# A change to a kernel

A Trainium2 kernel in raw Bass. Each change is traced through the code before it is run; then its result is given, and at the end why.

## The inputs

From the reference program:

~~~python
D_MODEL = 1024
BATCH = 1
SEQ = 256
DEPTH = 2
N_MIXERS = 4
F32 = jnp.float32
ROPE_THETA = 10000.0
DEEPNORM_ALPHA = (2.0 * DEPTH) ** 0.25
DEEPNORM_BETA = (8.0 * DEPTH) ** -0.25
LN_EPS = 1e-5
NEG_INF = -1e30
D_FF = ((8 * D_MODEL + 3 * 256 - 1) // (3 * 256)) * 256
RWKV_HEAD_DIM = 64
RWKV_HEADS = D_MODEL // RWKV_HEAD_DIM
RWKV_LORA_DECAY = 64
RWKV_LORA_ICLR = 64
RWKV_LORA_GATE = 128
RWKV_GN_EPS = 64e-5
GDN_HEAD_DIM = 128
GDN_HEADS = D_MODEL // GDN_HEAD_DIM
GDN_CONV = 4
GDN_CHUNK = 64
GDN_QKV = 3 * GDN_HEADS * GDN_HEAD_DIM
GDN_PROJ = 4 * GDN_HEADS * GDN_HEAD_DIM + 2 * GDN_HEADS
DIFF_HEADS = 8
DIFF_HEAD_DIM = D_MODEL // (2 * DIFF_HEADS)
ATTN_Q_BLOCK = 128
SWA_HEAD_DIM = 64
SWA_Q_HEADS = D_MODEL // SWA_HEAD_DIM
SWA_KV_HEADS = SWA_Q_HEADS // 8
SWA_WINDOW = 128
SWA_QKV = (SWA_Q_HEADS + 2 * SWA_KV_HEADS) * SWA_HEAD_DIM
N_META = 16
BLOCK = 128
SSD_HEADS = 8
SSD_HEAD_DIM = 64
SSD_D = SSD_HEADS * SSD_HEAD_DIM
SSD_GROUPS = 2
SSD_STATE = 64
def setup_inputs(seed=0):
    out = dict(first_inputs(seed))
    for name, value in second_inputs(seed + 1).items():
        if name != "x":
            out[name + "_2"] = value
    return out
def setup_inputs(seed=0):
    import zlib
    import numpy as np
    out = dict(_drawn_inputs(seed))
    spreads = {}
    factors = {'rwkv_w1': 8.0,
     'rwkv_w2': 8.0,
     'rwkv_a0': 5.752,
     'rwkv_k_k': 4.178,
     'rwkv_gn_g': 8.0,
     'rwkv_gn_b': 8.0,
     'gdn_norm_g': 8.0,
     'conv_b_2': 6.205,
     'd_skip_2': 8.0,
     'ssd_norm_g_2': 7.804,
     'fox_f_b_2': 27.984,
     'mla_q_norm_g_2': 8.0,
     'mla_kv_norm_g_2': 8.0}
    for name, (base, spread) in spreads.items():
        noise = np.random.default_rng([zlib.crc32(name.encode()), seed]).standard_normal(out[name].shape)
        drawn = base * np.exp(spread * noise) if base else spread * noise
        out[name] = jnp.asarray(drawn.astype(out[name].dtype))
    for name, factor in factors.items():
        out[name] = (out[name] * factor).astype(out[name].dtype)
    return out
~~~

## The kernel

This version passes the check below. Parts that the changes do not touch are left out, as marked.

~~~python
from contextlib import ExitStack
import numpy as np
import concourse.bass as bass
from concourse import mybir
ALU = mybir.AluOpType
ACT = mybir.ActivationFunctionType
F32 = mybir.dt.float32
F32R = mybir.dt.float32r
AX_X = mybir.AxisListType.X
P = 128
D = 1024
DT = D // P
SEQ = 256
# ... lines 14 to 20 left out
RING = 5
HIGHS = 3
# ... lines 23 to 25 left out
DECAY_SCALE = float(np.exp(-0.5))
# ... lines 27 to 32 stand in the diff
def _dense(name, layer, n_tiles, k_tiles):
# ... lines 34 to 93 left out
def param_columns():
    cols, at = {}, 0
    def add(name, n):
        nonlocal at
        cols[name] = at
        at += n
# ... lines 100 to 125 left out
def constants():
    parts, cols, at = [], {}, 0
    def add(name, a):
        nonlocal at
        a = np.asarray(a, np.float32)
        full = np.zeros((P, a.shape[1]), np.float32)
        full[: a.shape[0]] = a
        cols[name] = at
        at += a.shape[1]
        parts.append(full)
    i = np.arange(P)
# ... lines 137 to 145 stand in the diff
    lv = [(r // 2 ** (l + 1) == c // 2 ** (l + 1)) & (r // 2**l % 2 == 1) & (c // 2**l % 2 == 0) for l in range(7)]
    add("level0T", lv[0].T)
    for l in range(1, 7):
# ... lines 149 to 155 stand in the diff
    add("hsel8", np.concatenate([np.repeat(np.arange(8)[None, :] == j, P, 0) for j in range(8)], 1))
    add("reset64", np.broadcast_to((np.arange(SEQ) % 64 != 0)[None, :], (P, SEQ)))
    add("half", np.stack([i < 64, i >= 64], 1))
# ... lines 159 to 169 stand in the diff
        self.sent, self.taken, self.last = {}, {}, None
    def sig(self, sem):
        self.sent[sem] = self.sent.get(sem, 0) + 1
        self.last = (sem, self.sent[sem])
        return sem
    def nth(self, sem, n=1):
        self.taken[sem] = self.taken.get(sem, 0) + n
        return self.taken[sem]
def first_and_second_block(nc, stream, ada, params, consts, xin, cin, meta, out):
# ... lines 179 to 182 left out
    CC, _ = constants()
    nv, na, ng = nc.vector, nc.scalar, nc.gpsimd
    with ExitStack() as ctx:
        def sb(name, shape):
            return ctx.enter_context(nc.sbuf_tensor(name, shape, F32))
        def sem(name):
            return ctx.enter_context(nc.semaphore(name))
# ... lines 190 to 200 left out
        arena = over("arena", [P, SLOTS, DT, TALL], F32, arena_at)
# ... lines 202 to 206 left out
        con = sb("con", [P, CC["_n"]])
# ... lines 208 to 213 left out
        small = sb("small", [P, 3, TALL])
        silu_t = sb("silu_t", [P, 2, TALL])
        XX = sb("XX", [P, 4, 2, P])
        ZZ = sb("ZZ", [P, 4, P])
        TOK = sb("TOK", [P, 2, 3, P])
        AZ = sb("AZ", [P, 2, 2, P])
        PP = sb("PP", [P, 4, P])
# ... lines 221 to 226 stand in the diff
        slab_used = sem("slab_used")
        inputs_loaded, cond_loaded, consts_loaded = sem("inputs_loaded"), sem("cond_loaded"), sem("consts_loaded")
        ada_loaded = [sem(f"ada_loaded{n}") for n in range(HIGHS)]
        ada_used, first_piece, later_piece = sem("ada_used"), sem("first_piece"), sem("later_piece")
        piece_summed, ada_scaled = sem("piece_summed"), sem("ada_scaled")
# ... lines 232 to 237 left out
        vstep, astep, pool_step = sem("vector_step"), sem("scalar_step"), sem("pool_step")
        full = {r: [sem(f"bank{b}_full_for_{r}") for b in range(BANKS)] for r in ("vector", "scalar")}
        full_for_vector, full_for_scalar = full["vector"], full["scalar"]
        free = {r: [sem(f"bank{b}_free_by_{r}") for b in range(BANKS)] for r in ("vector", "scalar")}
# ... lines 242 to 246 left out
        square_added, base_ready, sums_ready = sem("square_added"), sem("residual_base_ready"), sem("base_sums_ready")
        shift_ready, shift_squared = sem("shift_ready"), sem("shift_squared")
        var_ready, std_ready = sem("var_ready"), sem("std_ready")
        normed, input_high_ready = sem("normed"), sem("input_high_ready")
        lerp_ready, lerp_used = sem("lerp_ready"), sem("lerp_used")
# ... lines 252 to 257 stand in the diff
        def square_sums(T):
# ... lines 259 to 261 left out
        def tl(i, j, T=SEQ, t0=0):
            return arena[:, i, j, t0:t0 + T]
        def pc(name, j=0, rows=P, width=1):
            return par[0:rows, PC[name] + j:PC[name] + j + width]
        def cm(name, w=P, off=0, rows=P, r0=0):
            return con[r0:rows, CC[name] + off:CC[name] + off + w]
        ident = cm("ident")
# ... lines 269 to 277 left out
        flat = lambda s, a, b: arena[:, s].rearrange("p j t -> p (j t)")[:, a:b]
# ... lines 279 to 284 left out
        MV = flat(3, 4 * TALL, 4 * TALL + 768).rearrange("p (n f) -> p n f", n=3)
        CB = flat(9, 0, 864).rearrange("p (g f) -> p g f", g=2)
        PKT = XX[:, :, :, :].rearrange("p a b f -> p (a b f)")[:, 0:864].rearrange("p (n f) -> p n f", n=2)
        def prob(h):
            return arena[:, 2, 4:7] if h % 2 else prob_even
# ... lines 290 to 295 stand in the diff
        block = ctx.enter_context(nc.Block())
        @block.sync
        def _(sp):
# ... lines 299 to 307 left out
            sp.dma_start(cond[:, :], cin).then_inc(cond_loaded, 16)
            for a in range(HIGHS):
                ada_slab(a)
            for dst, src in ((par[:, :], params), (arena[:, XAS, :, META:TALL], xin), (arena[:, US, :, 0:META], meta)):
                sp.dma_start(dst, src).then_inc(inputs_loaded, 16)
# ... lines 313 to 327 stand in the diff
                js = slice(4 * half, 4 * half + 4)
                sp.wait_ge(output_ready, 4 * half + 4)
                sp.dma_start(out[:, js], arena[:, US, js, META:TALL]).then_inc(stored, 16)
            sp.wait_ge(stored, 32)
        @block.tensor
        def _(eng):
            pe = Counts()
            prev = [None] * BANKS
            at, owed, given_back = [0], [], [0]
            def freed(b):
                r = prev[b] or "vector"
                n = pe.nth(free[r][b], 1 if prev[b] else 0)
                prev[b] = None
                return free[r][b], n
            def mm(o, l, r, start=True, stop_=True, hold=False):
                ins = nc.tensor.matmul(o, l, r, start=start, stop=stop_, skip_group_check=True)
                if owed and not hold:
                    ins.then_inc(owed.pop(0), 1)
                return ins
            def transpose_to(o, x, rows=P, hold=False):
                ins = nc.tensor.transpose(o, x, con[0:rows, CC["ident"]:CC["ident"] + rows])
                if owed and not hold:
                    ins.then_inc(owed.pop(0), 1)
                return ins
            def closing(b, reader):
                prev[b] = reader
                return full[reader][b]
            def told(b, reader):
                return full[reader][b]
# ... lines 357 to 517 left out
            def inverse(levels):
# ... lines 519 to 537 left out
            def sum_piece(n, b, ready):
                eng.wait_ge(ready, pe.nth(ready))
                eng.wait_ge(*freed(b))
                for f in range(DT):
                    m = mm(bank[b][:, f:f + 1], acc[:, n % 2, P * f:P * f + P], one[:, :], True, True, hold=f == 7)
                    if f == 7:
                        m.then_inc(piece_summed, 1)
                prev[b] = "vector"
# ... lines 546 to 549 left out
            B4 = [0, 1, 2, 3]
# ... lines 551 to 569 left out
            for n in range(8):
# ... lines 571 to 573 left out
                mm(bank[b][:, 0:SEQ], wk[0:64, :], small[0:64, 0, 0:SEQ], True, True, hold=True).then_inc(closing(b, "scalar"), 1)
                eng.wait_ge(*freed(b + 1))
# ... lines 576 to 581 stand in the diff
            eng.wait_ge(a2p, pe.nth(a2p))
            project("g2", 0, 8, 1, lambda k: small[:, 1, 0:SEQ], SEQ, B4, "scalar", final=True)
            left(PROJ_SLABS)
            eng.wait_ge(consts_loaded, 16)
# ... lines 586 to 588 left out
# ... lines 589 to 692 stand in the diff
            spread(small[0:16, 0, 0:SEQ], "hselT", 16, B4, told)
# ... lines 694 to 696 left out
            spread(small[0:16, 2, 0:SEQ], "hselT", 16, B4)
# ... lines 698 to 703 stand in the diff
            norm(SEQ)
            first_four("gdn", [("gdn_in", 0, n) for n in range(4)], SEQ, [told(b, "vector") for b in B4])
            prev[0:4] = ["scalar"] * 4
# ... lines 707 to 975 left out
        def _(eng):
# ... lines 977 to 1001 left out
            def scaled(a_slab):
                at = a_slab % HIGHS
                eng.wait_ge(ada_loaded[at], 16 * (a_slab // HIGHS + 1))
                for half in range(2):
                    k = 2 * (a_slab % PIECE_SLABS) + half
                    piece = a_slab // PIECE_SLABS
                    to = ada_ring[:, at, half] if k else acc[:, piece % 2]
                    if k == 0:
                        eng.wait_ge(piece_summed, piece - 1)
                    act(to, ada_ring[:, at, half], ACT.Copy, scale=cond[:, k:k + 1]).then_inc(a.sig(ada_scaled), 1)
# ... lines 1012 to 1039 left out
            def copies(n_tiles, banks, dst, func=ACT.Copy, T=SEQ, last=None, **kw):
                for n in range(n_tiles):
                    b = banks[n % len(banks)]
                    eng.wait_ge(full_for_scalar[b], a.nth(full_for_scalar[b]))
                    act(dst(n), bank[b][:, 0:T], func, **{k: v(n) for k, v in kw.items()}).then_inc(a.sig(last if last and n == n_tiles - 1 else free["scalar"][b]), 1)
# ... lines 1045 to 1047 left out
            B4 = [0, 1, 2, 3]
# ... lines 1049 to 1053 left out
            for n in range(8):
                for half, dst in ((0, 5), (1, 6)):
                    b = 2 * (n % 2) + half
                    eng.wait_ge(full_for_scalar[b], a.nth(full_for_scalar[b]))
                    act(tl(dst, n), bank[b][:, 0:SEQ], ACT.Sigmoid, bias=pc("a0" if half else "w0", n)).then_inc(a.sig(free["scalar"][b]), 1)
            for n in range(8):
                b = B4[n % 4]
# ... lines 1061 to 1067 stand in the diff
            eng.wait_ge(consts_loaded, 16)
            eng.wait_ge(v2a, a.nth(v2a))
            act(slot(9)[:, :, 0:SEQ], slot(2)[:, :, 0:SEQ], ACT.Square).then_inc(a.sig(a2p), 1)
# ... lines 1071 to 1101 stand in the diff
            act(slot(3)[:, :, 0:SEQ], slot(5)[:, :, 0:SEQ], ACT.Square).then_inc(a.sig(a2p), 1)
            eng.wait_ge(v2a, a.nth(v2a))
            act(small[0:16, 2, 0:SEQ], small[0:16, 2, 0:SEQ], ACT.Sqrt).then_inc(a.sig(a2v), 1)
            eng.wait_ge(ada_used, ADA_SLABS)
# ... lines 1106 to 1261 left out
        def _(eng):
            v = Counts()
            def over_tiles(ap, n, T):
                return ap.unsqueeze(1).to_broadcast([P, n, T])
# ... lines 1266 to 1373 left out
            def inverse(levels):
                for l in range(1, levels):
# ... lines 1376 to 1379 left out
                    for p in range(2):
                        eng.wait_ge(full_for_vector[2 + p], v.nth(full_for_vector[2 + p]))
                        first = 0 if l < levels - 1 else 1
# ... lines 1383 to 1385 left out
            def modulation(n, b):
                i, q = PIECES[n]
                at = slice(8 * q, 8 * q + 8)
                eng.wait_ge(piece_summed, n + 1)
                nv.tensor_tensor(mods[:, i, at], bank[b][:, 0:DT], pc(f"ada_b{i}", 8 * q, width=DT), ALU.add).then_inc(v.sig(free["vector"][b]), 1)
                eng.wait_ge(*v.last)
                nv.tensor_scalar(mod1[:, i, at], mods[:, i, at], 1.0, None, ALU.add).then_inc(v.sig(vstep), 1)
# ... lines 1393 to 1442 left out
            eng.wait_ge(lerp_used, v.nth(lerp_used))
# ... lines 1444 to 1449 stand in the diff
            eng.wait_ge(*v.last)
            eng.wait_ge(consts_loaded, 16)
            eng.wait_ge(a2v, v.nth(a2v))
            S = lambda i: slot(i)[:, :, 0:SEQ]
# ... lines 1454 to 1469 left out
            def pair(b, w_=512):
                return bank[b][:, 0:w_].rearrange("p (n f) -> p n f", n=2)
# ... lines 1472 to 1482 left out
            nv.scalar_tensor_tensor(out=S(5), in0=S(2), scalar=-1.0, in1=S(5), op0=ALU.mult, op1=ALU.mult).then_inc(v.sig(vstep), 1)
            nv.tensor_tensor(S(2), S(2), S(6), ALU.mult).then_inc(v.sig(vstep), 1)
            eng.wait_ge(*v.last)
            eng.wait_ge(a2v, v.nth(a2v))
# ... lines 1487 to 1530 stand in the diff
                shift, scale = mods[:, l, 8 * q:8 * q + 8], mod1[:, l, 8 * q + 8:8 * q + 16]
                nv.tensor_tensor(lnc[:, n, 0], g, scale, ALU.mult).then_inc(v.sig(vstep), 1)
                nv.tensor_tensor(lnc[:, n, 1], b, scale, ALU.mult).then_inc(v.sig(vstep), 1)
# ... lines 1534 to 1557 stand in the diff
                nv.tensor_tensor(tl(5, j)[:, 64:256], tl(5, j)[:, 64:256], bank[b][:, 64:256], ALU.add).then_inc(v.sig(v2p), 1)
            eng.wait_ge(*v.last)
            for q in range(4):
                eng.wait_ge(full_for_vector[q], v.nth(full_for_vector[q]))
                nv.tensor_tensor(two(5, q), two(5, q), pair(q), ALU.subtract).then_inc(v.sig(v2a), 1)
# ... lines 1563 to 1613 left out
            def decay_rows():
                softplus(8, SEQ)
                R = lambda n: arena[0:8, 9, n, 0:SEQ]
                nv.tensor_scalar(R(6), R(7), cols[0:8, 48:49], -1.0, ALU.mult, ALU.mult).then_inc(v.sig(vstep), 1)
                eng.wait_ge(*v.last)
# ... lines 1619 to 1624 stand in the diff
# ... lines 1625 to 1659 left out
                nv.tensor_tensor(XX[:, :, 1], GM[:, :, 0:P], over_tiles(cm("level0T"), 4, P), ALU.mult).then_inc(v.sig(vstep), 1)
# ... lines 1661 to 1857 left out
    def padded(a, rows=P, width=P):
# ... lines 1859 to 1894 left out
    for at, (name, layer, n, k) in enumerate(m):
# ... lines 1896 to 1902 left out
        piece = x["ada_w"][i][:, D * q:D * q + D].reshape(PIECE_SLABS, 2, P, D)
# ... lines 1904 to 1906 left out
    cols = param_columns()
# ... lines 1908 to 1960 left out
~~~

## The check

Each version is built for the chip and then run in the instruction-level simulator with its race detector on. The run must end, and the outputs must be finite and agree with the reference within bounds. A version can fail by a data race, a semaphore race, a deadlock, NaN or inf, wrong values, a read of memory that it has not written, or a refusal by the build. The simulator fills memory that was never written with NaN and refuses most reads of bytes that still belong to an earlier tile. The race detector takes semaphore waits and drains, with what follows from them, as order. Queue order serves between TensorE's matmuls and transposes, except in the row-tile case below; on another engine it does not order a compute instruction's write after an earlier compute instruction's read, whatever the distance. It also counts as data races, when nothing orders them, two engines on one PSUM bank and 32-partition quadrant, reads included; two matmuls from different row tiles of one tiling mode into one bank and quadrant; and two Pool instructions in which different Q7 cores both read or both write the same 16 partitions, the cores being counted from each operand's start partition. A wait on an engine's compute instruction covers its earlier compute instructions. Most reads of SBUF or PSUM bytes last written under another tensor's name are refused, padding included.

## Change 1, to the kernel above

~~~diff
--- before.py
+++ after.py
@@ -27,6 +27,7 @@
 BANKS = 8
 PIECES = [(0, 1), (0, 0)] + [(0, q) for q in range(2, 6)] + [(1, q) for q in range(6)]
 FIRST = 2
+PROJECTION_PIECES = 3
 PIECE_SLABS = 4
 ADA_SLABS = len(PIECES) * PIECE_SLABS
 PROJ_SLABS = 14
@@ -137,9 +138,6 @@
     r, c = i[:, None], i[None, :]
     add("ident", r == c)
     add("ones", np.ones((P, P)))
-    chunk = r // 64 == c // 64
-    add("strict64", (r < c) & chunk)
-    add("incl64", (r <= c) & chunk)
     add("nstrict", -1.0 * (r < c))
     add("later_neg", NEG * (r > c))
     add("key_neg", NEG * (c > r))
@@ -149,7 +147,6 @@
         add(f"level{l}", lv[l])
     add("hsel", np.concatenate([(np.arange(16)[None, :] == 2 * j + r // 64) for j in range(8)], 1))
     add("hselT", np.concatenate([(np.arange(16)[:, None] == 2 * j + c // 64) for j in range(8)], 1))
-    add("sel12", np.concatenate([np.repeat(np.arange(12)[:, None] == h, P, 1) for h in range(12)], 1))
     add("mean", np.full((P, P), 1.0 / D))
     add("half_mean", np.full((P, P), 2.0 / D))
     add("sign12", np.where(np.arange(12) < 8, 1.0, -1.0)[:, None])
@@ -159,11 +156,21 @@
     add("half_fox", 64.0**-0.5 * np.stack([i < 64, i >= 64], 1))
     add("half_mla", 96.0**-0.5 * np.stack([i < 64, i >= 64], 1))
     add("quarter_mla", 96.0**-0.5 * np.stack([i // 32 == q for q in range(4)], 1))
+    cols["_late"] = at
+    add("sel12", np.concatenate([np.repeat(np.arange(12)[:, None] == h, P, 1) for h in range(12)], 1))
     freq = (10000.0 ** (-np.arange(0, 32, 2, dtype=np.float32) / 32)).astype(np.float32)
     ang = (freq[i % 16][:, None] * np.arange(TALL, dtype=np.float32)[None, :]).astype(np.float32)
     add("cos", np.cos(ang))
     add("sin", np.sin(ang) * np.where(i % 32 < 16, -1.0, 1.0)[:, None])
     cols["_n"] = at
+    s64, t64 = r % 64, np.arange(64)[None, :]
+    add("before64", s64 < t64)
+    add("until64", s64 <= t64)
+    add("first64", lv[0].T[s64[:, 0], 0:64])
+    for l in range(1, 6):
+        add(f"merge64_{l}", lv[l][s64[:, 0], 0:64])
+    add("ident64", s64 == t64)
+    cols["_all"] = at
     return cols, np.concatenate(parts, 1)
 class Counts:
     def __init__(self):
@@ -221,6 +228,7 @@
         cols = sb("cols", [P, 64])
         TC = sb("TC", [P, 3, 24])[:, :, :]
         prob_even = sb("prob_even", [P, 3, TALL])[:, :, :]
+        masks = prob_even.rearrange("p a t -> p (a t)")[:, 0:CC["_all"] - CC["_n"]]
         WL = sb("WL", [P, DT, 4])[:, :, :]
         bank = [ctx.enter_context(nc.psum_tensor(f"bank{b}", [P, 512], F32)) for b in range(BANKS)]
         slab_loaded = [sem(f"slab_loaded{s}") for s in range(RING)]
@@ -252,6 +260,14 @@
         v2p, a2p = sem("vector_result_for_tensor"), sem("scalar_result_for_tensor")
         v2a, a2v = sem("vector_result_for_scalar"), sem("scalar_result_for_vector")
         p2v = sem("tensor_done_for_vector")
+        masks_loaded, late_loaded = sem("compact_masks_loaded"), sem("late_constants_loaded")
+        scratch_done = sem("late_region_free")
+        unit_ready = [sem(f"unit_triangle_ready{g}") for g in range(2)]
+        turned_ready = [sem(f"turned_ready{g}") for g in range(2)]
+        middle_ready = [sem(f"middle_factor_ready{g}") for g in range(2)]
+        inverse_step = [sem(f"inverse_step{g}") for g in range(2)]
+        sides_ready, solved_ready = sem("solve_sides_ready"), sem("solved_ready")
+        state_ready = sem("chunk_state_ready")
         XAS, US = 0, 1
         def x_sums(half, T):
             return acc[:, 0, TALL * half:TALL * half + T]
@@ -290,6 +306,21 @@
         def decay_col(i, h, sn):
             return TC[0:sn, i, 12 + h:13 + h]
         GM = arena[:, 3].rearrange("p j t -> p (j t)")[:, 0:2048].rearrange("p (u f) -> p u f", u=4)
+        def mask64(name, w=64):
+            return masks[:, CC[name] - CC["_n"]:CC[name] - CC["_n"] + w]
+        GRAM = flat(3, 0, 2048).rearrange("p (g e c s f) -> p g e c s f", g=2, e=2, c=2, s=2)
+        XR = XX.rearrange("p a b f -> p (a b f)").rearrange("p (g e c x f) -> p g e c x f", g=2, e=2, c=2, x=2)
+        ZR = ZZ.rearrange("p a f -> p (a f)").rearrange("p (g u f) -> p g u f", g=2, u=4)
+        late = con[:, CC["_late"]:CC["_n"]]
+        TOKENS = (TOK, late[:, 0:768].rearrange("p (c n f) -> p c n f", c=2, n=3))
+        SIDES = (AZ, late[:, 768:1280].rearrange("p (c e f) -> p c e f", c=2, e=2))
+        SOLVED = (PP.rearrange("p (c e) f -> p c e f", c=2), late[:, 1280:1792].rearrange("p (c e f) -> p c e f", c=2, e=2))
+        FACTOR_BANKS = ((4, 5), (2, 3))
+        CHUNK_BANKS = ((6, 7), (4, 5))
+        def tokens_of(tau, cc):
+            return slice(P * tau + 64 * cc, P * tau + 64 * cc + 64)
+        def half_rows(h):
+            return slice(64 * h, 64 * h + 64)
         def xview(T):
             return TALL - T
         norm_of = {"mixer": 0, "ffn": 1}
@@ -313,15 +344,18 @@
             for a in range(HIGHS, FIRST * PIECE_SLABS):
                 ada_slab(a)
             slab(0)
-            sp.dma_start(con[:, :], consts).then_inc(consts_loaded, 16)
+            sp.dma_start(con[:, 0:CC["_late"]], consts[:, 0:CC["_late"]]).then_inc(consts_loaded, 16)
+            sp.dma_start(masks, consts[:, CC["_n"]:CC["_all"]]).then_inc(masks_loaded, 16)
             for s in range(1, RING):
                 slab(s)
             for s in range(RING, PROJ_SLABS + RING):
                 slab(s)
-                if s - RING < FIRST * PIECE_SLABS:
+                if s - RING < PROJECTION_PIECES * PIECE_SLABS:
                     ada_slab(FIRST * PIECE_SLABS + s - RING)
-            for a in range(2 * FIRST * PIECE_SLABS, ADA_SLABS):
+            for a in range((FIRST + PROJECTION_PIECES) * PIECE_SLABS, ADA_SLABS):
                 ada_slab(a)
+            sp.wait_ge(scratch_done, 1)
+            sp.dma_start(late, consts[:, CC["_late"]:CC["_n"]]).then_inc(late_loaded, 16)
             for s in range(PROJ_SLABS + RING, slabs):
                 slab(s)
             for half in range(2):
@@ -576,6 +610,7 @@
                 mm(bank[b + 1][:, 0:SEQ], wk[64:128, :], small[64:128, 0, 0:SEQ], True, True, hold=True).then_inc(closing(b + 1, "scalar"), 1)
             project("rwkv_r", 0, 8, 8, L[1], SEQ, B4, "scalar", ready=lerp_ready)
             owed.append(lerp_used)
+            sum_piece(FIRST, 6, later_piece)
             project("rwkv_v", 0, 8, 8, L[0], SEQ, B4, "scalar", ready=lerp_ready)
             owed.append(lerp_used)
             project("g1", 0, 1, 8, L[1], SEQ, [4], "scalar", ready=lerp_ready, final=True)
@@ -589,104 +624,182 @@
             row_sums(3, 5, "scalar", "hsel", 16)
             eng.wait_ge(v2p, pe.nth(v2p))
             spread(small[0:16, 2, 0:SEQ], "hselT", 16, B4)
-            for j in range(DT):
-                if j == 0:
-                    sum_piece(FIRST, 0, later_piece)
-                if j == 0:
-                    eng.wait_ge(v2p, pe.nth(v2p))
+            eng.wait_ge(masks_loaded, 16)
+            for g in range(2):
+                eng.wait_ge(*freed(g))
+                for u in range(4):
+                    mm(bank[g][:, 256 + 64 * u:256 + 64 * u + 64], ident, mask64("ident64"), True, True)
+            def turn_tokens(g, j):
                 for tau in range(2):
-                    ts = slice(P * tau, P * tau + P)
                     b = 4 + tau
                     eng.wait_ge(*freed(b))
                     for n, s in enumerate((8, 4, 6, 5)):
-                        m = transpose_to(bank[b][:, P * n:P * n + P], arena[:, s, j, ts], hold=n == 3)
+                        m = transpose_to(bank[b][:, P * n:P * n + P], arena[:, s, j, P * tau:P * tau + P], hold=n == 3)
                         if n == 3:
-                            m.then_inc(told(b, "scalar"), 1)
+                            m.then_inc(closing(b, "scalar"), 1)
+            def grams(g, j):
+                for b in (6, 7):
+                    eng.wait_ge(*freed(b))
+                for tau in range(2):
+                    for src in range(2):
+                        for cc in range(2):
+                            for e in range(2):
+                                ts, rows, o = tokens_of(tau, cc), half_rows(e), 256 * tau + P * src
+                                last = tau and src and cc
+                                m = mm(bank[6 + e][half_rows(cc), o:o + P], arena[rows, (6, 4)[src], j, ts],
+                                       arena[rows, 5:8:2, j, ts], True, True, hold=last)
+                                if last:
+                                    m.then_inc(closing(6 + e, "vector"), 1)
+            def turn_unit(g):
+                eng.wait_ge(unit_ready[g], pe.nth(unit_ready[g]))
                 for u in range(4):
-                    tau, e = u // 2, u % 2
-                    ts = slice(P * tau, P * tau + P)
-                    b = 6 + e
+                    for cc in range(2):
+                        rows = half_rows(cc)
+                        last = u == 3 and cc
+                        m = mm(bank[g][rows, 64 * u:64 * u + 64], XR[rows, g, u // 2, u % 2, 1], ident[rows, rows], True,
+                               True, hold=last)
+                        if last:
+                            m.then_inc(told(g, "scalar"), 1)
+            def middle(g, l):
+                if l == 1:
+                    eng.wait_ge(turned_ready[g], pe.nth(turned_ready[g]))
+                else:
+                    eng.wait_ge(inverse_step[g], pe.nth(inverse_step[g]))
+                for u in range(4):
+                    for cc in range(2):
+                        rows = half_rows(cc)
+                        last = u == 3 and cc
+                        m = mm(bank[g][rows, 64 * u:64 * u + 64], GRAM[rows, g, u // 2, u % 2, 0, 0:64],
+                               XR[rows, g, u // 2, u % 2, 0], True, True, hold=last)
+                        if last:
+                            m.then_inc(told(g, "vector"), 1)
+            def merged(g, l):
+                b = 2 + g
+                if l == 1:
                     eng.wait_ge(*freed(b))
-                    rows = slice(64 * e, 64 * e + 64)
-                    ra = arena[rows, 5:8:2, j, ts]
-                    mm(bank[b][:, 0:256], arena[rows, 6, j, ts], ra, True, True)
-                    mm(bank[b][:, 256:512], arena[rows, 4, j, ts], ra, True, True, hold=True).then_inc(closing(b, "vector"), 1)
-                for p in range(2):
-                    eng.wait_ge(v2p, pe.nth(v2p))
-                    eng.wait_ge(*freed(2 + p))
-                    for u in (2 * p, 2 * p + 1):
-                        m = transpose_to(bank[2 + p][:, P * (u % 2):P * (u % 2) + P], XX[:, u, 1], hold=u % 2)
-                        if u % 2:
-                            m.then_inc(told(2 + p, "vector"), 1)
-                inverse(6)
-                sum_piece(FIRST + 1 + j, 0, later_piece)
-                eng.wait_ge(a2p, pe.nth(a2p, 2))
-                eng.wait_ge(v2p, pe.nth(v2p, 2))
+                eng.wait_ge(middle_ready[g], pe.nth(middle_ready[g]))
+                for u in range(4):
+                    if l < 5:
+                        for cc in range(2):
+                            rows = half_rows(cc)
+                            mm(bank[b][rows, P * u:P * u + 64], XR[rows, g, u // 2, u % 2, 1], ZR[rows, g, u], True, True)
+                    for cc in range(2):
+                        rows = half_rows(cc)
+                        last = u == 3 and cc
+                        m = mm(bank[b][rows, P * u + 64:P * u + P], ZR[rows, g, u], XR[rows, g, u // 2, u % 2, 1], True,
+                               True, hold=last)
+                        if last:
+                            m.then_inc(told(b, "vector"), 1)
+            def solve_sides(g):
                 for tau in range(2):
-                    b = 4 + tau
+                    b = FACTOR_BANKS[g][tau]
                     eng.wait_ge(*freed(b))
                     for e in range(2):
-                        m = mm(bank[b][:, 64 * e:64 * e + 64], GM[:, 2 * tau + e, 256:384],
-                               TOK[:, tau, 0, 64 * e:64 * e + 64], True, True, hold=e)
-                        if e:
-                            m.then_inc(told(b, "scalar"), 1)
+                        for cc in range(2):
+                            rows = half_rows(cc)
+                            last = e and cc
+                            m = mm(bank[b][rows, 64 * e:64 * e + 64], GRAM[rows, g, e, tau, 1, 0:64],
+                                   TOKENS[g][rows, tau, 0, half_rows(e)], True, True, hold=last)
+                            if last:
+                                m.then_inc(told(b, "scalar"), 1)
+            def solve(g):
                 for tau in range(2):
-                    eng.wait_ge(a2p, pe.nth(a2p))
-                    b = 4 + tau
+                    b = FACTOR_BANKS[g][tau]
+                    eng.wait_ge(sides_ready, pe.nth(sides_ready))
+                    for e in range(2):
+                        for cc in range(2):
+                            rows = half_rows(cc)
+                            last = e and cc
+                            m = mm(bank[b][rows, P * e:P * e + P], XR[rows, g, e, tau, 1], SIDES[g][rows, tau, e], True,
+                                   True, hold=last)
+                            if last:
+                                m.then_inc(closing(b, "scalar"), 1)
+                    if g == 1:
+                        prev[b] = None
+            def chunk_results(g):
+                eng.wait_ge(solved_ready, pe.nth(solved_ready, 2))
+                for b in CHUNK_BANKS[g]:
                     eng.wait_ge(*freed(b))
-                    for e in range(2):
-                        m = mm(bank[b][:, P * e:P * e + P], XX[:, 2 * tau + e, 1], AZ[:, tau, e], True, True, hold=e)
-                        if e:
-                            m.then_inc(told(b, "scalar"), 1)
+                T_, S_ = TOKENS[g], SOLVED[g]
+                four = [(e, cc) for cc in range(2) for e in range(2)]
                 for tau in range(2):
-                    eng.wait_ge(a2p, pe.nth(a2p))
-                    b = tau
-                    eng.wait_ge(*freed(b))
-                    for e in range(2):
-                        u, o = 2 * tau + e, slice(64 * e, 64 * e + 64)
-                        mm(bank[b][o, 0:P], PP[:, u, 0:64], GM[:, u, P:2 * P], True, True)
-                        mm(bank[b][o, P:2 * P], PP[:, u, 64:128], GM[:, u, P:2 * P], True, False)
-                        m = mm(bank[b][o, P:2 * P], TOK[:, tau, 0, o], GM[:, u, 3 * P:4 * P], False, True, hold=e)
-                        if e:
-                            m.then_inc(closing(b, "vector"), 1)
-                    for cc in range(2):
-                        c = 2 * tau + cc
-                        if c == 3:
-                            continue
-                        b = (2, 3, 6)[c]
-                        eng.wait_ge(*freed(b))
-                        rows = slice(64 * cc, 64 * cc + 64)
-                        for e in range(2):
-                            u, o = 2 * tau + e, slice(64 * e, 64 * e + 64)
-                            mm(bank[b][o, 0:64], TOK[rows, tau, 2, o], PP[rows, u, 64:128], True, False)
-                            m = mm(bank[b][o, 0:64], TOK[rows, tau, 1, o], TOK[rows, tau, 0, o], False, True,
-                                   hold=e and c == 0)
-                            if e and c == 0:
-                                m.then_inc(closing(b, "vector"), 1)
-                            if c:
-                                m = mm(bank[b][o, 64:128], PP[rows, u, 0:64], TOK[rows, tau, 2, o], True,
-                                       True, hold=e)
-                                if e:
-                                    m.then_inc(closing(b, "vector"), 1)
+                    o = P * tau
+                    to = lambda e, cc, at: bank[CHUNK_BANKS[g][cc]][half_rows(e), at:at + 64]
+                    gram = lambda e, cc, src: GRAM[half_rows(cc), g, e, tau, src, 64:P]
+                    for e, cc in four:
+                        mm(to(e, cc, o), S_[half_rows(cc), tau, e, 0:64], gram(e, cc, 0), True, True)
+                    for e, cc in four:
+                        mm(to(e, cc, o + 64), S_[half_rows(cc), tau, e, 64:P], gram(e, cc, 0), True, False)
+                    for e, cc in four:
+                        last = tau and e and cc
+                        m = mm(to(e, cc, o + 64), T_[half_rows(cc), tau, 0, half_rows(e)], gram(e, cc, 1), False, True,
+                               hold=last)
+                        if last:
+                            m.then_inc(closing(CHUNK_BANKS[g][1], "vector"), 1)
+                    states = [(e, cc) for e, cc in four if 2 * tau + cc < 3]
+                    for e, cc in states:
+                        mm(to(e, cc, 256 + o), T_[half_rows(cc), tau, 2, half_rows(e)], S_[half_rows(cc), tau, e, 64:P],
+                           True, False)
+                    for e, cc in states:
+                        mm(to(e, cc, 256 + o), T_[half_rows(cc), tau, 1, half_rows(e)],
+                           T_[half_rows(cc), tau, 0, half_rows(e)], False, True)
+                    for e, cc in states:
+                        if tau or cc:
+                            last = tau and e
+                            m = mm(to(e, cc, 320 + o), S_[half_rows(cc), tau, e, 0:64],
+                                   T_[half_rows(cc), tau, 2, half_rows(e)], True, True, hold=last)
+                            if last:
+                                m.then_inc(closing(CHUNK_BANKS[g][0], "vector"), 1)
+            for i in range(DT // 2):
+                sum_piece(FIRST + 1 + 2 * i, 2, later_piece)
+                if i == 0:
+                    eng.wait_ge(v2p, pe.nth(v2p))
+                for g in range(2):
+                    grams(g, 2 * i + g)
+                    turn_tokens(g, 2 * i + g)
+                for g in range(2):
+                    turn_unit(g)
+                for l in range(1, 6):
+                    for g in range(2):
+                        middle(g, l)
+                    for g in range(2):
+                        merged(g, l)
+                    if l == 2:
+                        sum_piece(FIRST + 2 + 2 * i, 6, later_piece)
+                for g in range(2):
+                    eng.wait_ge(inverse_step[g], pe.nth(inverse_step[g]))
+                prev[2] = prev[3] = None
+                for g in range(2):
+                    solve_sides(g)
+                for g in range(2):
+                    solve(g)
+                for g in range(2):
+                    chunk_results(g)
             for c in (1, 2):
-                eng.wait_ge(v2p, pe.nth(v2p))
+                eng.wait_ge(state_ready, pe.nth(state_ready))
                 eng.wait_ge(*freed(c))
                 for j in range(DT):
-                    m = mm(bank[c][:, 64 * j:64 * j + 64], arena[:, 9, j, P * (c - 1):P * c],
-                           arena[:, 2, j, 192:256], True, True, hold=j == 7)
-                    if j == 7:
-                        m.then_inc(closing(c, "vector"), 1)
-            eng.wait_ge(v2p, pe.nth(v2p))
+                    for e in range(2):
+                        rows = half_rows(e)
+                        last = j == 7 and e
+                        m = mm(bank[c][rows, 64 * j:64 * j + 64], arena[rows, 9, j, 64 * (c - 1):64 * c],
+                               arena[rows, (3, 4)[c - 1], j, 0:64], True, True, hold=last)
+                        if last:
+                            m.then_inc(closing(c, "vector"), 1)
+            eng.wait_ge(state_ready, pe.nth(state_ready))
             for j in range(DT):
                 b = B4[j % 4]
                 eng.wait_ge(*freed(b))
                 if j >= 4:
                     eng.wait_ge(v2p, pe.nth(v2p))
                 for c in (1, 2, 3):
-                    m = mm(bank[b][:, 64 * c:64 * c + 64], arena[:, (3, 4, 6)[c - 1], j, 0:P],
-                           tl(7, j)[:, 64 * c:64 * c + 64], True, True, hold=c == 3)
-                    if c == 3:
-                        m.then_inc(told(b, "vector"), 1)
+                    for e in range(2):
+                        rows = half_rows(e)
+                        last = c == 3 and e
+                        m = mm(bank[b][rows, 64 * c:64 * c + 64], arena[rows, (3, 4, 6)[c - 1], j, 0:64],
+                               tl(7, j)[rows, 64 * c:64 * c + 64], True, True, hold=last)
+                        if last:
+                            m.then_inc(told(b, "vector"), 1)
             eng.wait_ge(v2p, pe.nth(v2p, 4))
             row_sums(5, 4, "scalar", "hsel", 16)
             eng.wait_ge(a2p, pe.nth(a2p))
@@ -698,6 +811,7 @@
             spread(small[0:16, 1, 0:SEQ], "hselT", 16, B4)
             eng.wait_ge(v2p, pe.nth(v2p))
             sum_piece(len(PIECES) - 1, 0, later_piece)
+            eng.wait_ge(late_loaded, 16)
             out_projection("rwkv_out", 0, 8, lambda k: tl(5, k), SEQ)
             norm(SEQ)
             ffn("ffn_in", "ffn_in", "ffn_out", 0, SEQ, FT)
@@ -1061,7 +1175,12 @@
                 eng.wait_ge(full_for_scalar[b], a.nth(full_for_scalar[b]))
                 act(tl(7, n), bank[b][:, 0:SEQ], ACT.Copy).then_inc(a.sig(free["scalar"][b]), 1)
                 scaled(FIRST * PIECE_SLABS + n)
-            copies(8, B4, lambda n: tl(8, n))
+            for n in range(8):
+                b = B4[n % 4]
+                eng.wait_ge(full_for_scalar[b], a.nth(full_for_scalar[b]))
+                act(tl(8, n), bank[b][:, 0:SEQ], ACT.Copy).then_inc(a.sig(free["scalar"][b]), 1)
+                if n % 2:
+                    scaled((FIRST + 2) * PIECE_SLABS + n // 2)
             eng.wait_ge(full_for_scalar[4], a.nth(full_for_scalar[4]))
             act(small[:, 1, 0:SEQ], bank[4][:, 0:SEQ], ACT.Sigmoid).then_inc(a.sig(a2p), 1)
             copies(8, B4, lambda n: tl(US, n, SEQ, META), last=a2v)
@@ -1071,31 +1190,35 @@
             eng.wait_ge(v2a, a.nth(v2a))
             act(small[0:16, 2, 0:SEQ], small[0:16, 2, 0:SEQ], ACT.Sqrt).then_inc(a.sig(a2v), 1)
             eng.wait_ge(full_for_scalar[5], a.nth(full_for_scalar[5]))
-            act(small[0:16, 1, 0:SEQ], bank[5][0:16, 0:SEQ], ACT.Copy).then_inc(a.sig(free["scalar"][5]), 1)
+            act(small[0:16, 1, 0:SEQ], bank[5][0:16, 0:SEQ], ACT.Copy).then_inc(a.sig(astep), 1)
             eng.wait_ge(v2a, a.nth(v2a))
             act(slot(3)[:, :, 0:SEQ], slot(9)[:, :, 0:SEQ], ACT.Exp, scale=-DECAY_SCALE).then_inc(a.sig(a2v), 1)
             eng.wait_ge(v2a, a.nth(v2a))
             act(slot(5)[:, :, 0:SEQ], slot(5)[:, :, 0:SEQ], ACT.Exp, scale=-DECAY_SCALE).then_inc(a.sig(a2v), 1)
             act(slot(9)[:, :, 0:SEQ], slot(9)[:, :, 0:SEQ], ACT.Exp, scale=DECAY_SCALE).then_inc(a.sig(a2v), 1)
-            for j in range(DT):
-                s0 = (2 * FIRST + j) * PIECE_SLABS
-                for tau in range(2):
-                    b = 4 + tau
-                    eng.wait_ge(full_for_scalar[b], a.nth(full_for_scalar[b]))
-                    act(TOK[:, tau], bank[b][:, 0:384].rearrange("p (n f) -> p n f", n=3), ACT.Copy).then_inc(a.sig(astep), 1)
-                    act(AZ[:, tau, :, 0:64], bank[b][:, 384:512].rearrange("p (n f) -> p n f", n=2), ACT.Copy).then_inc(a.sig(a2p), 1)
-                scaled(s0)
-                scaled(s0 + 1)
-                for tau in range(2):
-                    b = 4 + tau
-                    eng.wait_ge(full_for_scalar[b], a.nth(full_for_scalar[b]))
-                    act(AZ[:, tau, :, 64:128], bank[b][:, 0:P].rearrange("p (n f) -> p n f", n=2), ACT.Copy).then_inc(a.sig(a2p), 1)
-                for tau in range(2):
-                    b = 4 + tau
-                    eng.wait_ge(full_for_scalar[b], a.nth(full_for_scalar[b]))
-                    act(PP[:, 2 * tau:2 * tau + 2], bank[b][:, 0:256].rearrange("p (n f) -> p n f", n=2), ACT.Copy).then_inc(a.sig(a2p), 1)
-                scaled(s0 + 2)
-                scaled(s0 + 3)
+            for i in range(DT // 2):
+                piece = FIRST + PROJECTION_PIECES + 2 * i
+                for g in range(2):
+                    for tau in range(2):
+                        b = 4 + tau
+                        eng.wait_ge(full_for_scalar[b], a.nth(full_for_scalar[b]))
+                        act(TOKENS[g][:, tau], bank[b][:, 0:384].rearrange("p (n f) -> p n f", n=3), ACT.Copy).then_inc(a.sig(astep), 1)
+                        act(SIDES[g][:, tau, :, 0:64], bank[b][:, 384:512].rearrange("p (n f) -> p n f", n=2), ACT.Copy).then_inc(a.sig(free["scalar"][b]), 1)
+                for g in range(2):
+                    eng.wait_ge(full_for_scalar[g], a.nth(full_for_scalar[g]))
+                    act(XR[:, g, :, :, 0], bank[g][:, 0:256].rearrange("p (e c f) -> p e c f", e=2, c=2), ACT.Copy).then_inc(a.sig(turned_ready[g]), 1)
+                for s in range(PIECE_SLABS * piece, min(PIECE_SLABS * (piece + 2), ADA_SLABS)):
+                    scaled(s)
+                for g in range(2):
+                    for tau in range(2):
+                        b = FACTOR_BANKS[g][tau]
+                        eng.wait_ge(full_for_scalar[b], a.nth(full_for_scalar[b]))
+                        act(SIDES[g][:, tau, :, 64:P], bank[b][:, 0:P].rearrange("p (n f) -> p n f", n=2), ACT.Copy).then_inc(a.sig(sides_ready), 1)
+                for g in range(2):
+                    for tau in range(2):
+                        b = FACTOR_BANKS[g][tau]
+                        eng.wait_ge(full_for_scalar[b], a.nth(full_for_scalar[b]))
+                        act(SOLVED[g][:, tau], bank[b][:, 0:256].rearrange("p (n f) -> p n f", n=2), ACT.Copy).then_inc(a.sig(solved_ready), 1)
             eng.wait_ge(full_for_scalar[4], a.nth(full_for_scalar[4]))
             act(small[0:16, 0, 0:SEQ], bank[4][0:16, 0:SEQ], ACT.Copy, scale=1.0 / 64).then_inc(a.sig(a2p), 1)
             eng.wait_ge(v2a, a.nth(v2a, 4))
@@ -1444,6 +1567,7 @@
             lerp(0, 3)
             eng.wait_ge(lerp_used, v.nth(lerp_used))
             lerp(2, 2)
+            modulation(FIRST, 6)
             eng.wait_ge(lerp_used, v.nth(lerp_used))
             lerp(5, 3)
             nv.tensor_scalar(cols[:, 8:16], par[:, PC["k_a"]:PC["k_a"] + 8], -1.0, 1.0, ALU.mult, ALU.add).then_inc(v.sig(vstep), 1)
@@ -1487,44 +1611,61 @@
             nv.tensor_tensor(S(6), S(2), S(9), ALU.mult).then_inc(v.sig(vstep), 1)
             nv.tensor_tensor(S(4), S(4), S(9), ALU.mult).then_inc(v.sig(v2p), 1)
             eng.wait_ge(*v.last)
-            nv.memset(S(9), 0.0).then_inc(v.sig(vstep), 1)
-            for j in range(DT):
-                if j == 0:
-                    modulation(FIRST, 0)
-                for u in range(4):
-                    b = 6 + u % 2
+            eng.wait_ge(masks_loaded, 16)
+            def four_units(ap, w):
+                return ap.unsqueeze(1).to_broadcast([P, 4, w])
+            def masked(g):
+                for e in range(2):
+                    eng.wait_ge(full_for_vector[6 + e], v.nth(full_for_vector[6 + e]))
+                    gram = bank[6 + e][:, :].rearrange("p (n f) -> p n f", n=4)
+                    nv.tensor_tensor(GRAM[:, g, e].rearrange("p c s f -> p (c s) f"), gram,
+                                     four_units(mask64("before64", P), P), ALU.mult).then_inc(v.sig(vstep), 1)
+                    nv.tensor_tensor(XR[:, g, e, :, 1], gram[:, 0:4:2, 0:64], over_tiles(mask64("first64"), 2, 64),
+                                     ALU.mult).then_inc(v.sig(free["vector"][6 + e]), 1)
+                eng.wait_ge(*v.last)
+                x = XR[:, g, :, :, 1]
+                nv.tensor_tensor(x, x, bank[g][:, 256:512].rearrange("p (e c f) -> p e c f", e=2, c=2),
+                                 ALU.add).then_inc(v.sig(unit_ready[g]), 1)
+            def middle(g, l):
+                eng.wait_ge(full_for_vector[g], v.nth(full_for_vector[g]))
+                nv.tensor_tensor(ZR[:, g], bank[g][:, 0:256].rearrange("p (u f) -> p u f", u=4),
+                                 four_units(mask64(f"merge64_{l}"), 64), ALU.mult).then_inc(v.sig(middle_ready[g]), 1)
+            def merged(g, l):
+                eng.wait_ge(full_for_vector[2 + g], v.nth(full_for_vector[2 + g]))
+                first = 0 if l < 5 else 1
+                x = XR[:, g].rearrange("p e c x f -> p (e c) x f")[:, :, first:2]
+                y = bank[2 + g][:, :].rearrange("p (u x f) -> p u x f", u=4, x=2)[:, :, first:2]
+                nv.tensor_tensor(x, x, y, ALU.add).then_inc(v.sig(inverse_step[g]), 1)
+            def chunk_results(g, j):
+                for cc in (1, 0):
+                    b = CHUNK_BANKS[g][cc]
                     eng.wait_ge(full_for_vector[b], v.nth(full_for_vector[b]))
-                    nv.tensor_tensor(GM[:, u].rearrange("p (n f) -> p n f", n=2), pair(b),
-                                          over_tiles(cm("strict64", 256), 2, 256), ALU.mult).then_inc(v.sig(free["vector"][b]), 1)
-                eng.wait_ge(*v.last)
-                nv.tensor_tensor(XX[:, :, 1], GM[:, :, 0:P], over_tiles(cm("level0T"), 4, P), ALU.mult).then_inc(v.sig(vstep), 1)
-                eng.wait_ge(*v.last)
-                for p in range(2):
-                    x = XX[:, 2 * p:2 * p + 2, 1]
-                    nv.tensor_tensor(x, x, over_tiles(ident, 2, P), ALU.add).then_inc(v.sig(v2p), 1)
-                for p in range(2):
-                    eng.wait_ge(full_for_vector[2 + p], v.nth(full_for_vector[2 + p]))
-                    nv.tensor_copy(XX[:, 2 * p:2 * p + 2, 0], pair(2 + p, 256)).then_inc(v.sig(v2p), 1)
-                inverse(6)
-                modulation(FIRST + 1 + j, 0)
-                for tau in range(2):
-                    eng.wait_ge(full_for_vector[tau], v.nth(full_for_vector[tau]))
-                    nv.tensor_tensor(tl(7, j)[:, P * tau:P * tau + P], tl(7, j)[:, P * tau:P * tau + P],
-                                          bank[tau][:, 0:P], ALU.add).then_inc(v.sig(vstep), 1)
-                    nv.tensor_copy(tl(5, j)[:, P * tau:P * tau + P], bank[tau][:, P:2 * P]).then_inc(v.sig(free["vector"][tau]), 1)
-                    for cc in range(2):
+                    got = bank[b][:, 0:256].rearrange("p (c q f) -> p c q f", c=2, q=2)
+                    mine = lambda s: tl(s, j).rearrange("p (c h f) -> p c h f", c=2, h=2)[:, :, cc]
+                    nv.tensor_tensor(mine(7), mine(7), got[:, :, 0], ALU.add).then_inc(v.sig(vstep), 1)
+                    nv.tensor_copy(mine(5), got[:, :, 1]).then_inc(v.sig(vstep), 1)
+                    for tau in range(2):
                         c = 2 * tau + cc
-                        if c == 3:
-                            continue
-                        b = (2, 3, 6)[c]
-                        eng.wait_ge(full_for_vector[b], v.nth(full_for_vector[b]))
-                        if c:
-                            for e in range(2):
-                                o = slice(64 * e, 64 * e + 64)
-                                nv.tensor_tensor(arena[o, 9, j, P * (c - 1) + 64 * e:P * (c - 1) + 64 * e + 64],
-                                                      bank[b][o, 64:128], con[o, CC["ident"] + 64 * e:CC["ident"] + 64 * e + 64],
-                                                      ALU.add).then_inc(v.sig(vstep), 1)
-                        nv.tensor_copy(arena[:, 2, j, 64 * c:64 * c + 64], bank[b][:, 0:64]).then_inc(v.sig(free["vector"][b]), 1)
+                        if c in (1, 2):
+                            nv.tensor_tensor(tl(9, j)[:, 64 * (c - 1):64 * c], bank[b][:, 320 + P * tau:384 + P * tau],
+                                             mask64("ident64"), ALU.add).then_inc(v.sig(vstep), 1)
+                    if cc:
+                        nv.tensor_copy(tl(2, j)[:, 64:P], bank[b][:, 256:320]).then_inc(v.sig(free["vector"][b]), 1)
+                    else:
+                        nv.tensor_copy(mine(2), bank[b][:, 256:512].rearrange("p (c h f) -> p c h f", c=2, h=2)[:, :, 0]).then_inc(v.sig(free["vector"][b]), 1)
+            for i in range(DT // 2):
+                modulation(FIRST + 1 + 2 * i, 2)
+                for g in range(2):
+                    masked(g)
+                for l in range(1, 6):
+                    for g in range(2):
+                        middle(g, l)
+                    for g in range(2):
+                        merged(g, l)
+                    if l == 2:
+                        modulation(FIRST + 2 + 2 * i, 6)
+                for g in range(2):
+                    chunk_results(g, 2 * i + g)
             eng.wait_ge(*v.last)
             for n, l, q in ((0, 0, 3), (1, 1, 0), (2, 1, 3)):
                 g, b = gain_and_bias(n)
@@ -1534,24 +1675,15 @@
                 eng.wait_ge(*v.last)
                 nv.tensor_tensor(lnc[:, n, 1], lnc[:, n, 1], shift, ALU.add).then_inc(v.sig(vstep), 1)
             eng.wait_ge(*v.last)
-            for s in (3, 4, 6):
-                nv.memset(arena[:, s, :, 0:P], 0.0).then_inc(v.sig(vstep), 1)
+            nv.memset(cols[:, 63:64], 0.0).then_inc(v.sig(scratch_done), 1)
             H = lambda c: arena[:, 2, :, 64 * c:64 * c + 64]
-            state = arena[:, 2, :, 192:256]
             wl = lambda c: WL[:, :, c:c + 1].to_broadcast([P, DT, 64])
-            eng.wait_ge(*v.last)
             for c in range(3):
-                if c == 0:
-                    nv.tensor_tensor(state, H(0), wl(0), ALU.mult).then_inc(v.sig(v2p), 1)
-                else:
+                if c:
                     eng.wait_ge(full_for_vector[c], v.nth(full_for_vector[c]))
                     nv.tensor_tensor(H(c), H(c), bank[c][:, :].rearrange("p (n f) -> p n f", n=DT), ALU.add).then_inc(v.sig(free["vector"][c]), 1)
                     eng.wait_ge(*v.last)
-                    nv.tensor_tensor(state, H(c), wl(c), ALU.mult).then_inc(v.sig(v2p if c == 1 else vstep), 1)
-                eng.wait_ge(*v.last)
-                for e in range(2):
-                    o = slice(64 * e, 64 * e + 64)
-                    nv.tensor_copy(arena[o, (3, 4, 6)[c], :, 64 * e:64 * e + 64], arena[o, 2, :, 192:256]).then_inc(v.sig(v2p if c == 2 and e else vstep), 1)
+                nv.tensor_tensor(arena[:, (3, 4, 6)[c], :, 0:64], H(c), wl(c), ALU.mult).then_inc(v.sig(state_ready), 1)
             for j in range(DT):
                 b = j % 4
                 eng.wait_ge(full_for_vector[b], v.nth(full_for_vector[b]))
@@ -1619,6 +1751,7 @@
                 for c in range(2):
                     cs = slice(P * c, P * c + P)
                     nv.tensor_tensor_scan(R(4)[:, cs], cm("ones", P, 0, 8), R(6)[:, cs], 0.0, ALU.mult, ALU.add).then_inc(v.sig(vstep), 1)
+            eng.wait_ge(late_loaded, 16)
             for n in range(24):
                 convolve(n, n % 4, XX[:, n % 4].rearrange("p a f -> p (a f)"), SEQ, "gdn_conv", 24)
                 if n == 5:
~~~

### Trace

**Step 1: hunks in order.**
- Constants: `PROJECTION_PIECES`; `strict64`/`incl64` dropped; `sel12`, `cos`, `sin` moved behind `_late`; compact masks placed behind `_n`.
- Buffers: `masks` is a view of `prob_even`. `late` (a part of `con`) holds the second pair's tokens, sides and solutions. `GRAM`, `XR`, `ZR` view slot 3, `XX`, `ZZ`. New semaphores.
- Sync: `con` load split, masks load, 12 instead of 8 interleaved ada slabs, late load after `scratch_done`.
- TensorE: `sum_piece(FIRST, 6, ...)` moved up; the loop over 8 j becomes 4 trips of two groups; banks 0 to 7; state products split by half.
- ScalarE: slabs 16 to 19 scaled in the v copies; bank 5 copy signals `astep`; new loop.
- VectorE: `modulation(FIRST, 6)` earlier, new loop, states without zero padding, a wait for `late_loaded`.

**Step 2: do the new views fit?** The masks are 64+64+64+5·64+64 = 576 columns. `prob_even` has 3·272 = 816 (TALL is SEQ plus 16). The late region is 1536+272+272 = 2080 columns, and the views need 1792. Both stay under the tensor's own name. TensorE and VectorE each wait `masks_loaded` 16 before reading masks. Indexing `lv[l]` with `s64[:, 0]` gives 128 rows by 64 columns. Space holds.

**Step 3: can the ada schedule jam?** Interleaved slabs are 8..19, and the rest start at (2+3)·4 = 20. The r copies scale 8..15, the v copies 16..19. Slab 16 opens piece 4 and waits `piece_summed` 3, which `sum_piece(FIRST)` supplies before the v projection. In the loop, trip 0 scales 20..27: slab 20 waits for 4, given by the sum of piece 3 at the head of the trip; slab 24 waits for 5, given at l == 2. The last trip is cut at 48. The slab order inside the projections is in omitted lines, so the ring interleave there is not settled; the visible counts agree.

**Step 4: grams and masks.** Row half e writes bank 6+e, and cc picks the output half, so different row tiles never meet in one bank and quadrant. `masked(g)` waits on both banks. The identity in columns 256:512 of bank g was written on TensorE before any gram, and the full signal of the grams follows it. Later `start=True` products clear bits but not those bytes, as the PSUM page of the Trainium skill says. `turn_unit(g)` waits `unit_ready[g]`, after VectorE's read of bank g. No overlap is left.

**Step 5: levels.** `turned_ready` precedes `middle(g,1)`, then `middle_ready`, `merged` into bank 2+g, and `inverse_step` alternate. At l=5 only the right halves are produced, and VectorE reads `first = 1`. Bank 2 is freed by the modulation of the trip's first piece before `merged(0,1)`. The `inverse_step` waits precede `prev[2] = prev[3] = None`, so dropping those owners loses no reader. Bank 6 at l == 2 takes the free signal of `masked(1)` first.

**Step 6: ownership of banks 4 and 5 in one trip.** Does every `freed(b)` that names ScalarE have a matching increment? `freed` takes one from `free[prev[b]][b]` whenever `prev[b]` is set. For bank 4 in trip 0, counting from the balance c at entry, after the first take:
- `turn_tokens(0, 0)` ends with `closing(b, "scalar")`: prev[4] = scalar.
- `turn_tokens(1, 1)`: `freed(4)` waits c+1; closing again.
- `solve_sides(0)`: FACTOR_BANKS[0] = (4, 5); `freed(4)` waits c+2; it then uses `told`, so prev[4] = None.
- `solve(0)`: `m.then_inc(closing(b, "scalar"), 1)` sets prev[4] = scalar. The reset `if g == 1: prev[b] = None` does not apply for g = 0.
- `solve(1)` touches banks 2 and 3 and clears only those.
- `chunk_results(0)` uses 6 and 7.
- `chunk_results(1)`: CHUNK_BANKS[1] = (4, 5); `eng.wait_ge(*freed(b))` asks `free["scalar"][4]` for c+3.

**Step 7: ScalarE increments of that semaphore.** In one trip, `act(SIDES[g][:, tau, :, 0:64], ...)` signals `free["scalar"][b]` once per g for b = 4, so two. The token copy signals `astep`. The second side copy signals `sides_ready`. The solution copy, the very reader that `closing` announced, signals `solved_ready`. Nothing else in the loop sends `free["scalar"][4]`. Supply is c+2, demand c+3. Bank 5 counts the same.

**Step 8: could a surplus cover it?** The former surplus candidate on bank 5, the copy of `bank[5][0:16]`, now signals `astep`, so it adds nothing. Any leftover on bank 4 would have to come from omitted lines, and each of the four trips spends one more than it receives, because `chunk_results(1)` leaves prev[4] = vector and the next trip starts with a vector take. A surplus would have to be four on both banks. The deficit thus ends in a stall, by the plain count in trip 0.

**Step 9: who is stuck?** TensorE has passed `solved_ready` 4 and stands at bank 4. ScalarE has no later increment of it before trip 1's `full_for_scalar[4]`, which only TensorE gives. VectorE finishes `chunk_results(0, 0)` and waits for bank 5. The wait in front of `scratch_done` never clears. A closed cycle.

**Step 10: anything before it?** `chunk_results` for g = 0 puts cc in the bank and e in the output half, so row tiles stay apart. Bank 7's closing at tau = 1 follows its last write, since the tau = 1 states have cc = 0 only. Start and accumulate pairs in one quadrant are not interrupted. `TOKENS[1]` is covered for TensorE by the second frees of banks 4 and 5. No race is found ahead of the stall.

**Step 11: the remaining places.** The state products keep row half e with output half e. The late load waits for `scratch_done`, which follows VectorE's waits on the last chunk banks, so it is ordered.

**Step 12: weighing.** One fault is certain on every schedule: the solution copies in banks 4 and 5 are registered with `closing` but never signal the free semaphore that `chunk_results(1)` then takes. The forecast is a hang in the first trip. The remaining doubt lies in increments hidden in omitted lines.

Verdict before the run: it deadlocks (chance of passing: 6 in 100).

### Result

The version deadlocked.

~~~text
DeadlockException: Deadlock detected!
simulate(): machine quiescent with 27 timeline(s) still parked — deadlock:
  core 0 I-1555: parked on SemWait { wait: SyncWait { sync_type: semaphore, id: 157, ant_name: Some("bank4_free_by_scalar"), wait_mode: sem_ge_imm, wait_value: Some(3), wait_reg: None }, receive_overhead_ns: 12 }
  core 0 I-162: parked on SemWait { wait: SyncWait { sync_type: semaphore, id: 112, ant_name: Some("ada_used"), wait_mode: sem_ge_imm, wait_value: Some(29), wait_reg: None }, receive_overhead_ns: 0 }
  core 0 I-17483: parked on SemWait { wait: SyncWait { sync_type: semaphore, id: 141, ant_name: Some("bank4_full_for_scalar"), wait_mode: sem_ge_imm, wait_value: Some(7), wait_reg: None }, receive_overhead_ns: 8 }
  core 0 I-20044: parked on SemWait { wait: SyncWait { sync_type: semaphore, id: 134, ant_name: Some("bank5_full_for_vector"), wait_mode: sem_ge_imm, wait_value: Some(1), wait_reg: None }, receive_overhead_ns: 7 }
[cut]
~~~

## Trying a fix

Steps 6 and 7 found this fault: `bank4_free_by_scalar` parked at 3 is the take of `freed(4)` in `chunk_results(1)`, against two increments. `solved_ready` already orders the solution copies, so `solve` must drop the owner for both groups, which mends bank 5 too.

~~~diff
--- before.py
+++ after.py
@@ -715,6 +715,5 @@
                             if last:
                                 m.then_inc(closing(b, "scalar"), 1)
-                    if g == 1:
-                        prev[b] = None
+                    prev[b] = None
             def chunk_results(g):
                 eng.wait_ge(solved_ready, pe.nth(solved_ready, 2))
~~~

Banks 4 and 5 now take two scalar frees per trip, matching the two `SIDES` copies that signal them, and one vector free across trips. `chunk_results(0)` has waited for `solved_ready` of both group 0 copies, so the dropped owner opens no race. The risk is a fault that the stall hid: the late load, the state products, or left-out users of banks 4 and 5 after the loop. The printed counts balance, so a pass is likely. Chance of passing: 83 in 100.

The patched version passed the check.

The pass confirms that the dropped owner closes the stall, and that nothing it hid fails the check; the patched version was not run on a chip. It cures the fault, for bank 5 by the same line, and adds no order: `chunk_results(1)` has taken `solved_ready` four times in the trip before it writes banks 4 and 5. It gives up no part of the change.

## Why change 1 failed

The deciding rule is in the code: a reader registered by `closing` must signal `free` if a later `freed(b)` is to take it. Otherwise the entry in `prev` must be cleared or replaced before that call, and another wait must cover the read before the bank is written again. Before the change the loop announced its copies from banks 4 and 5 with `told`, which leaves `prev` alone, and waits on `a2p` ordered them. A chip would hang too, since no instruction supplies the missing increment; not run.

The trace in hindsight. The forecast of a deadlock was right, by the real cause. Steps 6 and 7 decided it, with demand c+3 against supply c+2 on bank 4. The message settles c = 0, and with it step 8's doubt about a surplus from omitted lines. Step 3 left the order of the slab ring open for the same reason; the pass of the patched version shows that it does not jam. The trace named no second fault, and that run met none.

To carry over. When a copy out of a PSUM bank signals a dedicated semaphore instead of the bank's free semaphore, check that the reader is no longer registered in the ownership table when the bank is next taken, and that a wait covers the copy before the bank is next written. Count takes against increments for each bank through one trip, separately for each group, where a reset applies to only one of them.
